# A change to a kernel

A Trainium2 kernel in raw Bass. Each change is traced through the code before it is run; then its result is given, and at the end why.

## The inputs

From the reference program:

~~~python
D_MODEL = 1024
BATCH = 1
SEQ = 256
DEPTH = 2
RET_HEADS = 4
RET_DK = 64
RET_DV = 128
RET_CHUNK = 128
RET_THETA = 10000.0
DSA_HEADS = 8
DSA_KV_HEADS = 2
DSA_DH = 64
DSA_ROT = DSA_DH // 4
ROPE_THETA = 500000.0
IDX_HEADS = 4
IDX_DH = 64
IDX_ROT = IDX_DH // 4
TOPK_MAX = 256
Q_BLOCK = 128
GLA_HEADS = 4
GLA_DK = 64
GLA_DV = 128
GLA_RANK = 16
GLA_TAU = 16.0
GLA_CHUNK = 64
N_BRANCH = 3
RMS_EPS = 1e-6
RET_W = RET_HEADS * RET_DV
DSA_W = DSA_HEADS * DSA_DH
GLA_W = GLA_HEADS * GLA_DV
IN_WIDTH = sum(w for _, w in IN_SPLITS)
CTX_LEN = 256
GRID_W = 64
ROPE_BASE = 10000.0
NORM_EPS = 1e-6
NEG_INF = -1e30
A_HEADS = 8
A_KV_HEADS = 2
A_HEAD_DIM = 64
A_WIDTH = A_HEADS * A_HEAD_DIM
A_KV_WIDTH = A_KV_HEADS * A_HEAD_DIM
WINDOW = 128
A_BLOCK = 128
B_GROUPS = 8
B_WIDTH = D_MODEL // 2
B_GROUP_DIM = B_WIDTH // B_GROUPS
CHUNK = 128
EVEN_MIX = A_WIDTH + B_WIDTH
EVEN_IN = A_WIDTH + 2 * A_KV_WIDTH + 2 * B_WIDTH + EVEN_MIX
C_HEADS = 16
C_NOPE = 64
C_ROPE = 32
C_V = 64
def setup_inputs(seed=0):
    out = dict(first_inputs(seed))
    for name, value in second_inputs(seed + 1).items():
        if name != "x":
            out[name + "_2"] = value
    return out
def setup_inputs(seed=0):
    import zlib
    import numpy as np
    out = dict(_drawn_inputs(seed))
    spreads = {}
    factors = {'pre_norm': 5.281,
     'post_norm': 8.0,
     'gla_w_lr': 8.0,
     'gla_b_lr': 8.0,
     'w_br_dsa': 3.219,
     'ctx_2': 3.865,
     'norm_g_2': 4.465,
     'b_ada_2': 4.242,
     'sink0_2': 8.0,
     'gm_ln_g_2': 8.0,
     'gm_ln_b_2': 8.0,
     'gm_bs_2': 8.0,
     'q_norm_2': 8.0,
     'w_qb_2': 2.836,
     'kv_norm_2': 8.0}
    for name, (base, spread) in spreads.items():
        noise = np.random.default_rng([zlib.crc32(name.encode()), seed]).standard_normal(out[name].shape)
        drawn = base * np.exp(spread * noise) if base else spread * noise
        out[name] = __import__('jax').numpy.asarray(drawn.astype(out[name].dtype))
    for name, factor in factors.items():
        out[name] = (out[name] * factor).astype(out[name].dtype)
    return out
~~~

## The kernel

This version passes the check below. Parts that the changes do not touch are left out, as marked.

~~~python
from contextlib import ExitStack
import numpy as np
import concourse.bass as bass
from concourse import mybir
from concourse.alu_op_type import AluOpType as ALU
F32 = mybir.dt.float32
F32R = mybir.dt.float32r
I32 = mybir.dt.int32
U8 = mybir.dt.uint8
ACT = mybir.ActivationFunctionType
AX = mybir.AxisListType.X
P = 128
D = 1024
KD = D // P
S = 256
TT = S // P
# ... lines 17 to 22 left out
RING = 3
SLOT = 4096
# ... lines 25 to 33 left out
MERGES = 6
# ... lines 35 to 42 left out
SLOT1 = {_n: _s for _n, _, _s in RING1}
# ... lines 44 to 66 left out
E_WIDE = ("e_g0", "e_g1", "e_o0", "e_o1")
# ... lines 68 to 102 left out
    def __init__(self, units, before=None):
# ... lines 104 to 228 left out
def build(nc, x, weights, cols, k1, gmask, ident_in, wlr, context, k2, gate_in, out):
    ctx = ExitStack()
    with ctx:
# ... lines 232 to 240 left out
        ring_low = first_of("ring_low", [P, RING, SLOT], F32R)
        ring = sb("ring", [P, RING, SLOT])
        X = first_of("X", [P, TT + CT, D])
        sb("x_rows", [P, TT, D])
        xhi1 = sb("xhi1", [P, KD, S], F32R)
# ... lines 246 to 268 left out
        xlo1 = sb1("xlo1", [P, KD, S], F32R)
        merge_high = first_of("merge_high", [P, KD, 512], F32R)
# ... lines 271 to 294 left out
        out_high = first_of("out_high", [P, 2, KD, 512], F32R)
# ... lines 296 to 314 left out
        glaT = dsaqkv[:].rearrange("p t c -> p (t c)")[:, 0:1024].rearrange("p (k s) -> p k s", k=4)
# ... lines 316 to 377 left out
        ova = sbo("ova", [P, NT, D])
# ... lines 379 to 381 left out
        y_hi, y_lo = xhi1, hT2_low[:, :, S:2 * S]
# ... lines 383 to 408 left out
        def event(name):
            if name not in E_:
                E_[name] = sem(name)
            return E_[name]
        pro = Units([(f"{s}ada{m}", (2, 3, 0, 1)[m]) for m in range(SHIFTS) for s in ("s_", "")])
        lay1 = []
        for l in range(DEPTH):
            lay1.append(Units(units_of_layer1(l), lay1[-1] if lay1 else pro))
        le = Units(units_of_layer_e(), lay1[-1])
# ... lines 418 to 421 left out
        PLAIN = [(l, m) for l in range(DEPTH) for m in range(MERGES) if not summed_on_pe(l, m)]
# ... lines 423 to 425 left out
        def chunk2(name):
            return [n for n, _, _ in CH2].index(name)
        SLOT2 = {name: (BASE2 + at) % RING for name, _, at in CH2}
        BEFORE1 = [sum(m % RING == p for m in range(SHIFTS)) for p in range(RING)]
        PER1 = [sum(p == q for q in SLOT1.values()) for p in range(RING)]
        BEFORE2 = [BEFORE1[p] + DEPTH * PER1[p] for p in range(RING)]
        def arrived1(eng, name, l):
            p = SLOT1[name]
            at = [n for n, _ in CH1].index(name)
            eng.wait_ge(slot_full[p], 16 * (BEFORE1[p] + l * PER1[p] + sum(SLOT1[n] == p for n, _ in CH1[:at + 1])))
        def previous1(name):
            at = [n for n, _ in CH1].index(name)
            return [n for n, _ in CH1[:at] if SLOT1[n] == SLOT1[name]][-1:]
        def landed_count(name):
            return BEFORE2[SLOT2[name]] + sum(SLOT2[n] == SLOT2[name] for n, _, _ in CH2[:chunk2(name) + 1])
        def arrived2(eng, name):
            eng.wait_ge(slot_full[SLOT2[name]], 16 * landed_count(name))
        def previous(name):
            return [n for n, _, _ in CH2[:chunk2(name)] if SLOT2[n] == SLOT2[name]][-1:]
# ... lines 445 to 447 left out
        def step_heads(g):
            t, heads = E_UNITS[2 * g]
            return t, slice(heads[0], E_UNITS[2 * g + 1][1][-1] + 1)
        def e_which(name):
            return 2 if name[3] == "g" else 3
        def out_piece(h, i):
# ... lines 454 to 459 stand in the diff
        def piece1(q):
            name, i, _ = PIECES1[q]
            return name, i, ring[:, SLOT1[name], i * PIECE:(i + 1) * PIECE]
        def merge_piece(m, i):
            slot = SLOT1[f"merge{m}"]
            c = slice(i * 1024, (i + 1) * 1024)
            return ring[:, slot, c], merge_high[:, 2 * i:2 * i + 2, :].rearrange("p k c -> p (k c)"), ring_low[:, slot, c]
        def merge_count(l, m, i):
            return 4 * (sum(MERGES - f for f in SPLIT_FROM[:l]) + m - SPLIT_FROM[l]) + i + 1
        def next_half(l, g):
            n = g - 5
            m, t = n // 2, n % 2
            return (m, t) if SPLIT_FROM[l] <= m < MERGES and n >= 0 else None
        def piece1_used(eng, q, l):
            if q + 1 in ENDS1:
                name, i, _ = PIECES1[q]
                filled(eng, lay1[l], ("gq", "gk")[i // 4] if name == "gla_qk" else f"{name}1")
            else:
                eng.wait_ge(event("piece1_used"), l * INNER1 + (q + 1 - sum(e <= q for e in ENDS1)))
        def piece(q):
            name, i = E_SPLIT[q // SPLIT_PIECES], q % SPLIT_PIECES
            c = slice(i * 1024, (i + 1) * 1024)
            return name, i, ring[:, SLOT2[name], c], ring_low[:, SLOT2[name], c]
        def wide_piece(j, i):
            c = slice(i * 1024, (i + 1) * 1024)
            slot = SLOT2[E_WIDE[j]]
            if E_WIDE[j] == "e_g1" and i < 2:
                return ring[:, slot, c], whi[:, i, :], ring_low[:, slot, c]
            buf = wide_late if j == len(E_WIDE) - 1 else wide
            return (ring[:, slot, c], buf[:, 2 * i:2 * i + 2, :].rearrange("p k c -> p (k c)"), ring_low[:, slot, c])
        def last_piece(q):
            h, i = q // 4, q % 4
            slot = SLOT2[f"o_o{h}"]
            c = slice(i * 1024, (i + 1) * 1024)
            if h == 0:
                whole = ring_low[:, SLOT2["adah5"], c]
            else:
                whole = wide[:, 4 + 2 * i:6 + 2 * i, :].rearrange("p k c -> p (k c)") if i < 2 else evv_high[:, i - 2, :]
            return ring[:, slot, c], whole, ring_low[:, slot, c]
# ... lines 499 to 516 left out
        def filled(eng, u, name):
            b, n = u.count(name)
            eng.wait_ge(bank_full[b], n + 1)
            return bank[b]
        def emptied(eng, u, name):
            b, n = u.count(name)
            eng.wait_ge(bank_free[b], n + 2)
# ... lines 524 to 529 left out
        def _(sp):
            def load(n, slot, width):
                sp.dma_start(ring[:, slot, 0:width], weights[n][:, 0:width]).then_inc(slot_full[slot], 16)
            sp.dma_start(col[:], cols).then_inc(event("col_in"), 16)
            for c in range(RING):
                load(c, c, CH0[c][1])
                if c == 1:
                    sp.dma_start(X[:, 0:TT, :], x.rearrange("(t p) d -> p t d", p=P)).then_inc(event("x_in"), 16)
            for c in range(RING, len(CH0)):
                filled(sp, pro, f"s_ada{c - RING}")
                load(c, c % RING, CH0[c][1])
            for l in range(DEPTH):
                for c, (name, width) in enumerate(CH1):
                    if c < RING and l == 0:
                        filled(sp, pro, f"s_ada{len(CH0) - RING + c}")
                    elif c < RING:
                        filled(sp, lay1[l - 1], ("out00", "out10", "out11")[c])
                    for old in previous1(name):
                        if old in SPLIT1:
                            sp.wait_ge(event("lo1_ready"), l * len(PIECES1) + SPLIT1[old])
                        elif old.startswith("ada") and not summed_on_pe(l, int(old[3])):
                            sp.wait_ge(event("ada_sum"), sum_number(l, int(old[3])))
                        else:
                            filled(sp, lay1[l], last1(old))
                    slot = SLOT1[name]
                    sp.dma_start(ring[:, slot, 0:width],
                                 weights[l * len(CH1) + (len(CH0) + c)][:, 0:width]).then_inc(slot_full[slot], 16)
                    if name == "merge5":
                        filled(sp, lay1[l], "do1")
                        sp.dma_start(gate_bias, gate_in[2 * l]).then_inc(event("gate_in"), 16)
                        sp.dma_start(post_row, gate_in[2 * l + 1]).then_inc(event("gate_in"), 16)
            last2 = {name: (le, "gs3" if name == "e_ws" else "s_" + name if name[0] == "a" else
                            f"eout{NT - 1}{name[3]}" if name[2] == "o" else
# ... lines 563 to 569 stand in the diff
                    filled(sp, lay1[-1], ("out00", "out10", "out11")[c])
                for old in previous(name):
                    if old.startswith("adah"):
                        sp.wait_ge(event("ada_sum"), SUMS1 + int(old[4]) - 3)
                    else:
                        filled(sp, last2[old][0], last2[old][1])
                load(BASE2 + c, SLOT2[name], width)
                if name == "o_q":
                    filled(sp, le, f"eout{NT - 1}0")
                    sp.dma_start(gate_bias2, gate_in[2 * DEPTH]).then_inc(event("gate_in"), 16)
                if c == RING - 1:
                    sp.wait_ge(event("x_ready"), (DEPTH + 1) * TT)
                    sp.dma_start(kk[:], k2[:, 0:N_K2]).then_inc(event("kk_in"), 16)
            sp.wait_ge(event("x2_ready"), NT)
            sp.dma_start(fing, k2[:, N_K2:N_K2 + D]).then_inc(event("fing_in"), 16)
            for t in range(TT):
                sp.wait_ge(event("out_left"), t + 1)
                sp.dma_start(out[0, t * P:(t + 1) * P, 0:512], Y2[:, t, 0:512]).then_inc(stored, 16)
            sp.wait_ge(stored, 16 * 2 * TT)
# ... lines 589 to 591 left out
        def _(pe):
# ... lines 593 to 598 left out
            def ada_rows(u, name, slot):
                ps = begin(u, "s_" + name)
                for k in range(KD):
                    g = k % 4
                    mm = pe.matmul(ps[GROUP * g:GROUP * (g + 1), :], cst[:, k, :], ring[:, slot, k * 512:(k + 1) * 512],
# ... lines 604 to 616 left out
            def ada1(l, m):
                if summed_on_pe(l, m):
                    ada(lay1[l], f"ada{m}", msum[m % 2])
                else:
                    ada_summed(lay1[l], f"ada{m}", msum[m % 2], sum_number(l, m))
# ... lines 622 to 629 left out
            def project(u, name, slot, t, width):
                ps = begin(u, name)
                for k in range(KD):
                    mm = pe.matmul(ps[:, 0:width], hT[:, k, t * P:(t + 1) * P],
                                   ring[:, slot, k * width:(k + 1) * width],
                                   start=(k == 0), stop=(k == KD - 1))
                done(u, name, mm)
            def project_split(name, l, part=None):
                for q, (n, i, width) in enumerate(PIECES1):
                    if n != name or (part is not None and part != i // (KD // 2)):
                        continue
                    if i == 0:
                        for t in range(TT):
                            begin(lay1[l], f"{name}{t}")
                    pe.wait_ge(event("lo1_ready"), l * len(PIECES1) + (q + 1))
                    rows = PIECE // width
                    for t in range(TT):
                        o = bank[lay1[l].at[f"{name}{t}"][0]]
                        for j in range(rows):
                            k = i * rows + j
                            hi, low = xhi1[:, k, t * P:(t + 1) * P], xlo1[:, k, t * P:(t + 1) * P]
                            at = slice(j * width, (j + 1) * width)
# ... lines 652 to 701 left out
            for l in range(DEPTH):
# ... lines 703 to 706 left out
                slot = landed("idx")
# ... lines 708 to 852 left out
                def merge_half(m, t):
                    for i in (2 * t, 2 * t + 1):
                        pe.wait_ge(event("merge_low"), merge_count(l, m, i))
                        for r in range(TT):
                            o = begin(u, f"merge{m}{r}") if i == 0 else bank[u.at[f"merge{m}{r}"][0]]
                            for k in (2 * i, 2 * i + 1):
                                hi, low = xhi1[:, k, r * P:(r + 1) * P], xlo1[:, k, r * P:(r + 1) * P]
                                whole, rest = merge_high[:, k, :], ring_low[:, SLOT1[f"merge{m}"], k * 512:(k + 1) * 512]
                                for n, (a, b) in enumerate(((hi, whole), (hi, rest), (low, whole))):
                                    mm = pe.matmul(o[:, :], a, b, start=(k == 0 and n == 0), stop=(k == KD - 1 and n == 2))
                            if i == 3:
                                done(u, f"merge{m}{r}", mm)
                    if t == 0:
                        mm.then_inc(event("merge_half"), 1)
                def gap(g):
# ... lines 868 to 886 left out
                    if g == 12:
                        turn_branch("glaT", glag, "gla_ready")
# ... lines 889 to 891 left out
                for name in ("ret_g", "dsa_g", "gla_g") + tuple(f"merge{m}" for m in range(MERGES)):
                    split = name[0:5] == "merge" and int(name[5]) >= SPLIT_FROM[l]
                    slot = None if name in SPLIT1 or split else landed(name)
                    for t in range(TT):
                        if name in SPLIT1:
                            project_split(name, l, t)
                        elif split:
                            merge_half(int(name[5]), t)
                        else:
                            project(u, f"{name}{t}", slot, t, 512)
                        gap(g)
                        g += 1
                    if name.startswith("merge"):
                        m = int(name[5])
                        if summed_on_pe(l, m):
                            ada_rows(u, f"ada{m}", landed(f"ada{m}"))
                        if 0 < m <= SHIFTS:
                            ada1(l, m - 1)
# ... lines 910 to 919 stand in the diff
                            done(u, f"br{b}{t}{h}", mm)
                for t in range(TT):
                    pe.wait_ge(event("y_ready"), l * TT + (t + 1))
                    for h in range(2):
                        ps = begin(u, f"yT{t}{h}")
# ... lines 925 to 930 left out
                for t in range(TT):
                    for h in range(2):
                        emptied(pe, u, f"yT{t}{h}")
                    for h in range(2):
                        ps = begin(u, f"out{t}{h}")
                        for k in range(KD):
                            if (t, h, k) == (1, 1, KD // 2):
                                if l + 1 < DEPTH:
                                    turn_x1(l + 1, 0)
                                else:
# ... lines 941 to 947 stand in the diff
                                mm = pe.matmul(ps[:, :], a, b, start=(k == 0 and m == 0), stop=(k == KD - 1 and m == 2))
                        done(u, f"out{t}{h}", mm)
            def landed2(name):
                arrived2(pe, name)
                return SLOT2[name]
            def project_wide(u, name, j, t):
                ps = begin(u, name)
                for k in range(KD):
                    if k % 2 == 0:
                        pe.wait_ge(event("wide_low"), 4 * j + k // 2 + 1)
                    hi, low = xhi[:, k, t * P:(t + 1) * P], xlo[:, k, t * P:(t + 1) * P]
                    at = slice((k % 2) * 512, (k % 2) * 512 + 512)
                    _, whole, rest = wide_piece(j, k // 2)
                    for n, (a, b) in enumerate(((hi, whole[:, at]), (hi, rest[:, at]), (low, whole[:, at]))):
                        mm = pe.matmul(ps[:, :], a, b, start=(k == 0 and n == 0), stop=(k == KD - 1 and n == 2))
                done(u, name, mm)
            def gates_e(j):
                ps = begin(le, f"e_g0{j}")
                for k in range(KD):
# ... lines 967 to 969 left out
                    whole, rest = wide[:, k, j * P:(j + 1) * P], ring_low[:, SLOT2["e_g0"], at:at + P]
                    for n, (a, b) in enumerate(((whole, xhi), (rest, xhi), (whole, xlo))):
                        mm = pe.matmul(ps[:, :], a, b[:, k, :], start=(k == 0 and n == 0), stop=(k == KD - 1 and n == 2))
                done(le, f"e_g0{j}", mm)
            def project2(u, name, slot, t, width):
                ps = begin(u, name)
                for k in range(KD):
                    mm = pe.matmul(ps[:, 0:width], hT2[:, k, t * P:(t + 1) * P],
                                   ring[:, slot, k * width:(k + 1) * width], start=(k == 0), stop=(k == KD - 1))
# ... lines 979 to 989 left out
            slot = landed2("e_kv")
            for i, t in enumerate(E_ORDER):
# ... lines 992 to 994 left out
                project2(u, f"e_kv{t}", slot, t, 256)
            for q in range(len(E_SPLIT) * SPLIT_PIECES):
# ... lines 997 to 1002 left out
                for n, t in enumerate(E_ORDER):
# ... lines 1004 to 1008 left out
                    for k in range(2 * i, 2 * i + 2):
                        at = slice((k % 2) * 512, (k % 2) * 512 + 512)
                        hi, lo_ = xhi[:, k, t * P:(t + 1) * P], xlo[:, k, t * P:(t + 1) * P]
                        whole, rest = whi[:, q % 2, at], piece(q)[3][:, at]
                        for m, (a, b) in enumerate(((hi, whole), (hi, rest), (lo_, whole))):
# ... lines 1014 to 1075 left out
            for g in range(E_STEPS):
# ... lines 1077 to 1104 left out
                if g in E_SPATIAL:
                    slot = landed2("e_ws")
# ... lines 1107 to 1137 left out
            def gates_turned(n):
                slot = landed2(f"o_g{n}")
# ... lines 1140 to 1155 left out
            slot = landed2("o_kvb")
# ... lines 1157 to 1169 left out
            slot = landed2("o_qb")
# ... lines 1171 to 1207 left out
            def project_last(t, i, first, last):
# ... lines 1209 to 1211 left out
                for k in range(first, last):
# ... lines 1213 to 1216 left out
                    _, whole, rest = last_piece(4 * h + k // 2)
                    hi, low = y_hi[:, k, t * P:(t + 1) * P], y_lo[:, k, t * P:(t + 1) * P]
# ... lines 1219 to 1240 left out
        def _(act):
# ... lines 1242 to 1265 left out
            def scale_x1(l, t):
# ... lines 1267 to 1273 left out
                ins.then_inc(free(lay1[l], f"xT{t}0"), 1)
# ... lines 1275 to 1294 left out
            for l in range(DEPTH):
# ... lines 1296 to 1311 left out
                def high(first, last):
                    for q in range(first, last):
# ... lines 1314 to 1318 left out
                        act.activation(whi1[:, q % BUFFERS, :], w, ACT.Copy).then_inc(event("hi1_ready"), 1)
                for t in range(TT):
# ... lines 1321 to 1323 left out
                    act.activation(xhi1[:, :, c], hT[:, :, c], ACT.Copy).then_inc(event("xhi1_ready"), 1)
# ... lines 1325 to 1397 left out
                def merge_halves_high(g):
# ... lines 1399 to 1401 left out
                    if t == 0:
                        arrived1(act, f"merge{m}", l)
                    if m == SPLIT_FROM[l]:
                        filled(act, u, "gla_g1")
                    elif t == 0:
                        act.wait_ge(event("merge_half"), (merge_count(l, m - 1, 0) - 1) // 4 + 1)
                    else:
                        filled(act, u, f"merge{m - 1}1")
                    for i in (2 * t, 2 * t + 1):
                        w, whole, _ = merge_piece(m, i)
                        act.activation(whole, w, ACT.Copy).then_inc(event("merge_high"), 1)
# ... lines 1413 to 1416 left out
                for name in ("ret_g", "dsa_g", "gla_g") + tuple(f"merge{m}" for m in range(MERGES)):
                    for t in range(TT):
                        merge_halves_high(g)
                        if name[0] == "m":
# ... lines 1421 to 1423 left out
                            for r in ((t,) if m < SPLIT_FROM[l] else (0, 1) if t else ()):
                                copy_out(u, f"{name}{r}", G[:, r, m * 512:(m + 1) * 512], func=ACT.Copy if m < 3 else ACT.Sigmoid)
# ... lines 1426 to 1450 left out
                        if g == 12:
                            branch_out("glaT", glaT)
                            for r in range(TT):
                                emptied(act, u, f"merge2{r}")
                                act.activation(G[:, r, 0:1536], G[:, r, 0:1536], ACT.Sigmoid).then_inc(event("g_sig"), 1)
                        if g == 13:
                            branch_out("dsaT", dsaT)
                        g += 1
# ... lines 1459 to 1474 stand in the diff
                        settle()
                        if 2 * t + h:
                            act.wait_ge(event("o_ssq"), (l * TT + t) * 2 + h)
                        act.activation(o_sq, ps[:, :], ACT.Square, accum_out=st[:, 72 + 2 * t + h:73 + 2 * t + h]).then_inc(event("o_ssq"), 1)
                    act.wait_ge(event("o_part"), l * TT + (t + 1))
                    act.wait_ge(event("o_ssq"), (l * TT + t) * 2 + 2)
                    act.activation(st[:, 78 + t:79 + t], st[:, 73 + 2 * t:74 + 2 * t], ACT.Sqrt, scale=1.0 / D,
# ... lines 1482 to 1485 left out
                    elif t == 0:
# ... lines 1487 to 1490 left out
            def copy_rows(u, name, dst, ps, func=ACT.Copy, **more):
                act.activation(dst, ps, func, **more).then_inc(free(u, name), 1)
            u = le
            def rows_high(t):
                emptied(act, u, f"xT{t}0")
                emptied(act, u, f"xT{t}1")
                act.activation(xhi[:, :, t * P:(t + 1) * P], hT2[:, :, t * P:(t + 1) * P], ACT.Copy).then_inc(event("xhi_ready"), 1)
# ... lines 1498 to 1502 left out
            def split_high(q):
                name, i, w, _ = piece(q)
# ... lines 1505 to 1508 left out
                act.activation(whi[:, q % 2, :], w, ACT.Copy).then_inc(event("hi_ready"), 1)
            def wide_high(j, i):
# ... lines 1511 to 1517 left out
                w, whole, _ = wide_piece(j, i)
                act.activation(whole, w, ACT.Copy).then_inc(event("wide_high"), 1)
            def mixed_high(t):
                ps = filled(act, u, f"eyT{t}")
                act.activation(xhi[:, 4:KD, t * P:(t + 1) * P], ps[:, :].rearrange("p (k c) -> p k c", k=4),
                               ACT.Copy).then_inc(event("yhi_ready"), 1)
            def attended_high(t):
                emptied(act, u, f"eo{t}")
                c = slice(t * P, (t + 1) * P)
                act.activation(xhi[:, 0:4, c], egT[:, :, c], ACT.Copy).then_inc(event("ea_high"), 1)
# ... lines 1528 to 1534 left out
            for t in E_ORDER:
                ps = filled(act, u, f"e_kv{t}")
                step(act.activation(eqk[:, t, 512:640], ps[:, 0:P], ACT.Copy))
# ... lines 1538 to 1667 left out
            def last_high(q):
# ... lines 1669 to 1672 left out
                w, whole, _ = last_piece(q)
                act.activation(whole, w, ACT.Copy).then_inc(event("last_high"), 1)
            def values_high(j):
                emptied(act, u, f"mo{j}")
                act.activation(y_hi[:, j, :], hT2[:, j, 0:S], ACT.Copy).then_inc(event("oy_high"), 1)
# ... lines 1678 to 1694 left out
            for t in range(TT):
# ... lines 1696 to 1702 left out
                act.activation(st2[:, 8 + t:9 + t], st2[:, n - 1:n], ACT.Sqrt, scale=1.0 / D,
# ... lines 1704 to 1706 left out
                act.activation(Y2[:, t, 512:1024], Y2[:, t, 512:1024], ACT.Copy,
# ... lines 1708 to 1711 left out
        def _(pool):
# ... lines 1713 to 1718 left out
            whole = ti[:, 0, :].rearrange("p (t c) -> p t c", t=TT)
# ... lines 1720 to 1725 left out
            for dst, quarter in ((sinT, 0.0), (cosT, 0.25)):
# ... lines 1727 to 1732 left out
                for n, part in enumerate(TWO_PI):
                    if n > 0:
                        settle()
                    step(pool.tensor_scalar(whole, turn[:], part, None, ALU.mult))
                    settle()
                    step(pool.tensor_tensor(dst[:], ang[:] if n == 0 else dst[:], whole, ALU.subtract))
# ... lines 1739 to 1745 left out
            for l in range(DEPTH):
                u = lay1[l]
                def rotate(v, half, f0, heads):
# ... lines 1749 to 1755 left out
                    step(pool.tensor_tensor(x1, T[0], T[1], ALU.subtract))
# ... lines 1757 to 1772 left out
                emptied(pool, u, "gk")
                for i in range(1, len(LEVELS)):
                    pool.wait_ge(event("gexp"), l * 8 + i)
                    if i >= 3:
# ... lines 1777 to 1782 stand in the diff
                settle()
                step(pool.tensor_tensor(y1, T[0], T[1], ALU.subtract))
                step(pool.tensor_tensor(y2, T[2], T[3], ALU.add))
            u = le
# ... lines 1787 to 1831 left out
        def _(dve):
# ... lines 1833 to 1851 left out
            def mod_sum(slot, rows, v, bias=None):
                for k in range(KD):
                    w = ring[:, slot, k * 512:(k + 1) * 512]
                    if k == 0 and bias is None:
                        step(dve.tensor_scalar(rows, w, cst[:, k, v:v + 1], None, ALU.mult))
                    elif k == 0:
# ... lines 1858 to 1875 left out
            def norm_x1(l, t):
                dve.wait_ge(event("x_ssq"), l * TT + (t + 1))
                dve.tensor_scalar(st[:, 2 + t:3 + t], st[:, t:t + 1], 1.0 / D, EPS, ALU.mult, ALU.add).then_inc(event("x_var"), 1)
# ... lines 1879 to 1888 left out
            def scale_x1(l, t):
# ... lines 1890 to 1895 left out
                ins.then_inc(free(lay1[l], f"xT{t}1"), 1)
# ... lines 1897 to 1904 left out
            def norm_x2(n, order, parts, part):
                first, last = parts[part]
                dve.wait_ge(event("h2_ssq"), NT * n + last)
# ... lines 1908 to 1925 left out
            for l in range(DEPTH):
# ... lines 1927 to 1938 left out
                def low(first, last):
                    for q in range(first, last):
                        dve.wait_ge(event("hi1_ready"), l * len(PIECES1) + (q + 1))
                        dve.tensor_tensor(wlo1[:, q % BUFFERS, :], piece1(q)[2], whi1[:, q % BUFFERS, :],
                                          ALU.subtract).then_inc(event("lo1_ready"), 1)
                for t in range(TT):
                    dve.wait_ge(event("xhi1_ready"), l * TT + (t + 1))
                    c = slice(t * P, (t + 1) * P)
                    dve.tensor_tensor(xlo1[:, :, c], hT[:, :, c], xhi1[:, :, c], ALU.subtract).then_inc(event("xlo1_ready"), 1)
# ... lines 1948 to 1966 left out
                def scores(t, pieces):
                    n = P * (t + 1)
                    first = 0 if t == 0 else P
# ... lines 1970 to 2054 left out
                def gla_take(i):
                    kind = LEVELS[i]
                    for r in range(2):
                        ps = filled(dve, u, f"g{i}_{r}")
                        if kind == "cross":
                            dve.tensor_copy(AT[:, r, 2], ps[:, 0:2 * P].rearrange("p (j c) -> p j c", j=2)).then_inc(free(u, f"g{i}_{r}"), 1)
# ... lines 2061 to 2069 left out
                        ins.then_inc(free(u, f"g{i}_{r}"), 1)
# ... lines 2071 to 2074 left out
                def chunk_sum(m):
                    if not summed_on_pe(l, m):
                        arrived1(dve, f"ada{m}", l)
# ... lines 2078 to 2080 left out
                        mod_sum(SLOT1[f"ada{m}"], msum[m % 2], conds(l, m)[0], bias)
# ... lines 2082 to 2103 left out
                for name in ("ret_g", "dsa_g", "gla_g") + tuple(f"merge{m}" for m in range(MERGES)):
                    for t in range(TT):
                        if name in SPLIT1:
                            low(48 + 4 * g, min(52 + 4 * g, len(PIECES1)))
                        if next_half(l, g):
                            m, half = next_half(l, g)
                            for i in (2 * half, 2 * half + 1):
                                w, whole, rest = merge_piece(m, i)
                                dve.wait_ge(event("merge_high"), merge_count(l, m, i))
                                dve.tensor_tensor(rest, w, whole, ALU.subtract).then_inc(event("merge_low"), 1)
                        if name[0:5] == "merge" and t == 0 and int(name[5]) > 0:
# ... lines 2115 to 2121 left out
                        for i in (g - 5, g - 4) if g in (5, 7, 9) else ():
                            tq, heads = DSA_UNITS[i]
                            n, nh = P * (tq + 1), len(heads)
                            first = 0 if tq == 0 else P
# ... lines 2126 to 2129 left out
                            dve.scalar_tensor_tensor(lv, ps[:, :].rearrange("p (h n) -> p h n", h=nh), 0.125,
                                                     sc[:, first:first + n].unsqueeze(1).broadcast_to([P, nh, n]),
# ... lines 2132 to 2146 left out
                            filled(dve, u, "do1")
                            dve.wait_ge(event("dexp"), l * 6 + 6)
                            step(dve.reciprocal(st[:, 80:96], sm[:].rearrange("p t h -> p (t h)")))
                            gated("do", st[:, 80:96], 8, dsag, "dsa_ready", 2)
                        g += 1
# ... lines 2152 to 2165 stand in the diff
                for b in range(3):
                    for t in range(TT):
                        for h in range(2):
                            name = f"br{b}{t}{h}"
                            ps = filled(dve, u, name)
                            gv = G[:, t, b * D + h * 512:b * D + h * 512 + 512]
# ... lines 2172 to 2175 left out
                            emptied(dve, u, name)
                            emptied(dve, u, f"br{b - 1}{t}{h}")
                            settle()
                            ins = dve.tensor_tensor(yv, yv, gv, ALU.add)
                            if b == 2 and h == 1:
# ... lines 2181 to 2188 stand in the diff
                        ps = filled(dve, u, f"yT{t}{h}")
# ... lines 2190 to 2200 stand in the diff
                        for i in range(2):
                            emptied(dve, u, f"gb{i}")
                        c = slice(h * 512, (h + 1) * 512)
                        dve.wait_ge(event("o_ssq"), (l * TT + t) * 2 + h + 1)
                        dve.tensor_tensor(Y[:, t, c], ps[:, :], gpb[:, c], ALU.mult).then_inc(free(u, f"out{t}{h}"), 1)
                        if h == 0:
                            dve.tensor_scalar(st[:, 76 + t:77 + t], st[:, 72 + 2 * t:73 + 2 * t], 1.0 / D, EPS,
# ... lines 2208 to 2223 left out
                    elif t == 0:
# ... lines 2225 to 2233 left out
            def add_half(u, name, t, h, v, tmp):
                ps = filled(dve, u, f"{name}{t}{h}")
                c = slice(h * 512, (h + 1) * 512)
# ... lines 2237 to 2243 left out
            def rows_low(i):
                dve.wait_ge(event("xhi_ready"), i + 1)
                c = slice(E_ORDER[i] * P, (E_ORDER[i] + 1) * P)
                dve.tensor_tensor(xlo[:, :, c], hT2[:, :, c], xhi[:, :, c], ALU.subtract).then_inc(event("xlo_ready"), 1)
            def split_low(q):
                _, _, w, rest = piece(q)
                dve.wait_ge(event("hi_ready"), q + 1)
                dve.tensor_tensor(rest, w, whi[:, q % 2, :], ALU.subtract).then_inc(event("lo_ready"), 1)
            def wide_low(j, i):
                dve.wait_ge(event("wide_high"), 4 * j + i + 1)
                w, whole, rest = wide_piece(j, i)
                dve.tensor_tensor(rest, w, whole, ALU.subtract).then_inc(event("wide_low"), 1)
# ... lines 2256 to 2271 left out
            for t in range(NT):
# ... lines 2273 to 2275 left out
                dve.tensor_scalar(evv[:, t, :], evv[:, t, :], st2[:, 12 + t:13 + t], None, ALU.subtract).then_inc(event("ln_c"), 1)
# ... lines 2277 to 2315 left out
            def attended_low(t):
                dve.wait_ge(event("ea_high"), t + 1)
                c = slice(t * P, (t + 1) * P)
                dve.tensor_tensor(xlo[:, 0:4, c], egT[:, :, c], xhi[:, 0:4, c], ALU.subtract).then_inc(event("ea_low"), 1)
# ... lines 2320 to 2330 left out
            def mixed_low(t):
# ... lines 2332 to 2334 left out
                dve.tensor_tensor(xlo[:, 4:KD, c], ps[:, :].rearrange("p (k c) -> p k c", k=4),
                                  xhi[:, 4:KD, c], ALU.subtract).then_inc(free(u, f"eyT{t}"), 1)
# ... lines 2337 to 2470 left out
            def last_low(q):
                w, whole, rest = last_piece(q)
                dve.wait_ge(event("last_high"), q + 1)
                dve.tensor_tensor(rest, w, whole, ALU.subtract).then_inc(event("last_low"), 1)
            def values_low(j):
                dve.wait_ge(event("oy_high"), j + 1)
                dve.tensor_tensor(y_lo[:, j, :], hT2[:, j, 0:S], y_hi[:, j, :], ALU.subtract).then_inc(event("oy_low"), 1)
# ... lines 2478 to 2492 left out
            for t in range(TT):
                for i, (at, width) in enumerate(O_PIECES[t]):
# ... lines 2495 to 2504 left out
                    if i == len(O_PIECES[t]) - 2:
# ... lines 2506 to 2511 left out
                        dve.tensor_scalar(st2[:, 5 + t:6 + t], ssq, 1.0 / D, EPS, ALU.mult, ALU.add).then_inc(event("f_part"), 1)
# ... lines 2513 to 2566 left out
    for name, width, _ in CH2:
# ... lines 2568 to 2647 left out
~~~

## The check

Each version is built for the chip and then run in the instruction-level simulator with its race detector on. The run must end, and the outputs must be finite and agree with the reference within bounds. A version can fail by a data race, a semaphore race, a deadlock, NaN or inf, wrong values, a read of memory that it has not written, or a refusal by the build. The simulator fills memory that was never written with NaN and refuses most reads of bytes that still belong to an earlier tile. The race detector takes semaphore waits and drains, with what follows from them, as order. Queue order serves between TensorE's matmuls and transposes, except in the row-tile case below; on another engine it does not order a compute instruction's write after an earlier compute instruction's read, whatever the distance. It also counts as data races, when nothing orders them, two engines on one PSUM bank and 32-partition quadrant, reads included; two matmuls from different row tiles of one tiling mode into one bank and quadrant; and two Pool instructions in which different Q7 cores both read or both write the same 16 partitions, the cores being counted from each operand's start partition. A wait on an engine's compute instruction covers its earlier compute instructions. Most reads of SBUF or PSUM bytes last written under another tensor's name are refused, padding included.

## Change 1, to the kernel above

~~~diff
--- before.py
+++ after.py
@@ -454,6 +454,11 @@
             slot = SLOT1[f"out{h}"]
             c = slice(i * 1024, (i + 1) * 1024)
             return (ring[:, slot, c], out_high[:, h, 2 * i:2 * i + 2, :].rearrange("p k c -> p (k c)"), ring_low[:, slot, c])
+        def branch_piece(i):
+            slot = SLOT1["br2"]
+            c = slice(i * D, (i + 1) * D)
+            return ring[:, slot, c], merge_high[:, 2 * i:2 * i + 2, :].rearrange("p k c -> p (k c)"), ring_low[:, slot, c]
+        glaT_high, glaT_low = xhi1[:, 0:4, :], xlo1[:, 0:4, :]
         SPLIT1 = {name: q + 1 for q, (name, _, _) in enumerate(PIECES1)}
         ENDS1 = sorted([*SPLIT1.values(), SPLIT1["gla_qk"] - 4])
         INNER1 = len(PIECES1) - len(ENDS1)
@@ -563,7 +568,7 @@
                             f"{name}{NT - 1}" if name[2] == "g" else f"{name}{E_ORDER[-1]}") for name, _, _ in CHE}
             last2.update({n: (lo, unit) for n, unit in (("o_kv", f"o_kv{NT - 1}"), ("o_q", "o_q1"), ("o_kvb", f"ov{NT - 1}1"),
                                                         ("o_qb", "oqb12"), ("o_g0", "o_g01"), ("o_g1", "o_g11"))})
-            filled(sp, lay1[-1], "br111")
+            filled(sp, lay1[-1], "br211")
             sp.dma_start(X[:, TT:NT, :], context.rearrange("(t p) d -> p t d", p=P)).then_inc(event("ctx_in"), 16)
             for c, (name, width, _) in enumerate(CH2):
                 if c < RING:
@@ -910,10 +915,20 @@
                 for b, name in enumerate(("retT", "dsaT", "glaT")):
                     slot = landed(f"br{b}")
                     for t in range(TT):
-                        emptied(pe, u, f"{name}{t}")
+                        if b == 2:
+                            pe.wait_ge(event("gla_low"), l + 1)
+                        else:
+                            emptied(pe, u, f"{name}{t}")
                         for h in range(2):
                             ps = begin(u, f"br{b}{t}{h}")
-                            for k in range(4):
+                            for k in range(4) if b == 2 else ():
+                                pe.wait_ge(event("br_low"), 4 * l + k + 1)
+                                _, whole, rest = branch_piece(k)
+                                hi, low = glaT_high[:, k, t * P:(t + 1) * P], glaT_low[:, k, t * P:(t + 1) * P]
+                                c = slice(h * 512, (h + 1) * 512)
+                                for m, (a, w) in enumerate(((hi, whole), (hi, rest), (low, whole))):
+                                    mm = pe.matmul(ps[:, :], a, w[:, c], start=(k == 0 and m == 0), stop=(k == 3 and m == 2))
+                            for k in range(4) if b < 2 else ():
                                 mm = pe.matmul(ps[:, :], branchT[b][:, k, t * P:(t + 1) * P],
                                                ring[:, slot, k * D + h * 512:k * D + h * 512 + 512],
                                                start=(k == 0), stop=(k == 3))
@@ -941,7 +956,10 @@
                                     turn_x2(le, 1, E_ORDER[0])
                                     turn_x2(le, 2, E_ORDER[1])
                             if k % 2 == 0 and t == 0:
-                                pe.wait_ge(event("out_low"), 8 * l + 4 * h + k // 2 + 1)
+                                if h == 1 and k >= 4:
+                                    pe.wait_ge(event("out_low_far"), 2 * l + k // 2 - 1)
+                                else:
+                                    pe.wait_ge(event("out_low"), 6 * l + 4 * h + k // 2 + 1)
                             hi, low = y_high[:, k, t * P:(t + 1) * P], xlo1[:, k, t * P:(t + 1) * P]
                             whole, rest = out_high[:, h, k, :], ring_low[:, slots[h], k * 512:(k + 1) * 512]
                             for m, (a, b) in enumerate(((hi, whole), (hi, rest), (low, whole))):
@@ -1459,16 +1477,29 @@
                     if name.startswith("merge") and summed_on_pe(l, int(name[5])):
                         m = int(name[5])
                         ada_out(u, f"ada{m}", msum[m % 2], f"ada{m - 2}" if m > 1 else None)
-                for h in range(2):
-                    arrived1(act, f"out{h}", l)
-                    for i in range(4):
+                filled(act, u, f"merge{MERGES - 1}1")
+                for t in range(TT):
+                    emptied(act, u, f"glaT{t}")
+                act.activation(glaT_high, glaT, ACT.Copy).then_inc(event("gla_high"), 1)
+                arrived1(act, "br2", l)
+                for i in range(4):
+                    w, whole, _ = branch_piece(i)
+                    act.activation(whole, w, ACT.Copy).then_inc(event("br_high"), 1)
+                def out_high_of(h, first, last):
+                    if first == 0:
+                        arrived1(act, f"out{h}", l)
+                    for i in range(first, last):
                         w, whole, _ = out_piece(h, i)
                         act.activation(whole, w, ACT.Copy).then_inc(event("out_high"), 1)
+                out_high_of(0, 0, 4)
+                out_high_of(1, 0, 2)
                 for t in range(TT):
                     for h in range(2):
                         ps = filled(act, u, f"yT{t}{h}")
                         act.activation(y_high[:, 4 * h:4 * h + 4, t * P:(t + 1) * P], ps[:, :].rearrange("p (k c) -> p k c", k=4),
                                        ACT.Copy).then_inc(event("y_high_ready"), 1)
+                    if t == 0:
+                        out_high_of(1, 2, 4)
                 for t in range(TT):
                     for h in range(2):
                         ps = filled(act, u, f"out{t}{h}")
@@ -1777,6 +1808,10 @@
                         for r in range(2):
                             filled(pool, u, f"g{i - 2}_{r}")
                     pool.tensor_tensor(KL[:, i % 2], gkT[:], E[i % 2], ALU.mult).then_inc(event("gkl"), 1)
+                for i in range(2, 4):
+                    w, whole, rest = out_piece(1, i)
+                    pool.wait_ge(event("out_high"), 8 * l + 4 + i + 1)
+                    pool.tensor_tensor(rest, w, whole, ALU.subtract).then_inc(event("out_low_far"), 1)
             def rotate2(x1, x2, y1, y2, c, s, T):
                 for q, (a, b) in enumerate(((x1, c), (x2, s), (x2, c), (x1, s))):
                     step(pool.tensor_tensor(T[q], a, b, ALU.mult))
@@ -2152,14 +2187,19 @@
                     if name.startswith("merge"):
                         m = int(name[5])
                         if m == MERGES - 1:
+                            dve.wait_ge(event("gla_high"), l + 1)
+                            dve.tensor_tensor(glaT_low, glaT, glaT_high, ALU.subtract).then_inc(event("gla_low"), 1)
                             chunk_sum(m)
                         if 0 < m <= SHIFTS:
                             mod_out(u, f"ada{m - 1}", m - 1, l + 1, conds(l, m - 1))
-                def out_rest(h):
-                    for i in range(4):
-                        w, whole, rest = out_piece(h, i)
-                        dve.wait_ge(event("out_high"), 8 * l + 4 * h + i + 1)
-                        dve.tensor_tensor(rest, w, whole, ALU.subtract).then_inc(event("out_low"), 1)
+                def out_rest(h, i):
+                    w, whole, rest = out_piece(h, i)
+                    dve.wait_ge(event("out_high"), 8 * l + 4 * h + i + 1)
+                    dve.tensor_tensor(rest, w, whole, ALU.subtract).then_inc(event("out_low"), 1)
+                def branch_rest(i):
+                    w, whole, rest = branch_piece(i)
+                    dve.wait_ge(event("br_high"), 4 * l + i + 1)
+                    dve.tensor_tensor(rest, w, whole, ALU.subtract).then_inc(event("br_low"), 1)
                 dve.wait_ge(event("g_sig"), l * 2 + 2)
                 emptied(dve, u, f"merge{MERGES - 1}0")
                 emptied(dve, u, f"merge{MERGES - 1}1")
@@ -2181,8 +2221,13 @@
                                 ins.then_inc(event("y_ready"), 1)
                             else:
                                 step(ins)
-                    if b == 1:
-                        out_rest(0)
+                            if (b, t, h) == (1, 0, 1):
+                                branch_rest(0)
+                            elif (b, t, h) == (1, 1, 0):
+                                for i in range(1, 4):
+                                    branch_rest(i)
+                            elif b == 2 and 2 * t + h < 3:
+                                out_rest(0, 2 * t + h)
                 for t in range(TT):
                     for h in range(2):
                         dve.wait_ge(event("y_high_ready"), (l * TT + t) * 2 + h + 1)
@@ -2190,11 +2235,14 @@
                         c = slice(t * P, (t + 1) * P)
                         dve.tensor_tensor(xlo1[:, 4 * h:4 * h + 4, c], ps[:, :].rearrange("p (k c) -> p k c", k=4),
                                           y_high[:, 4 * h:4 * h + 4, c], ALU.subtract).then_inc(free(u, f"yT{t}{h}"), 1)
+                    if t == 0:
+                        out_rest(0, 3)
                     for h in range(2) if t == 0 else ():
                         ps = filled(dve, u, f"gb{h}")
                         c = slice(h * 512, (h + 1) * 512)
                         dve.tensor_tensor(gpb[:, c], ps[:, :], post_row[:, c], ALU.mult).then_inc(free(u, f"gb{h}"), 1)
-                out_rest(1)
+                for i in range(2):
+                    out_rest(1, i)
                 for t in range(TT):
                     for h in range(2):
                         ps = filled(dve, u, f"out{t}{h}")
~~~

### Trace

1. The hunks in order.
 - Helpers: `branch_piece(i)` gives `ring` slot br2 columns i*1024 to (i+1)*1024, the matching 1024 values of `merge_high`, and `ring_low` at the same slot and columns. `glaT_high`, `glaT_low` are the first four k-rows of `xhi1`, `xlo1`.
 - SP: the context load waits for br211 instead of br111.
 - PE: br2 becomes three products per k, gated by `gla_low` and `br_low`. The out matmuls wait on `out_low` (6 per layer) and `out_low_far` (2 per layer).
 - ACT: writes `glaT_high` and the br2 whole parts; out1 pieces 2 and 3 move after the first yT row.
 - Pool: subtracts out1 pieces 2 and 3.
 - DVE: writes `glaT_low` and the br2 rests; the out rests are spread out.

2. Shapes. `glaT` is rearranged to 4 x 256 per partition; `xhi1[:, 0:4, :]` is 4 x 256. Two k-rows of `merge_high` are 2 x 512 = 1024 = D. Old br2 read column `k * D + h * 512`; new piece k starts at k*D and `w[:, c]` takes h*512 to h*512+512. Four pieces end at 4096 = SLOT. Each matmul has a 128-column stationary part and 512 output columns, one bank. Start falls at k=0, m=0 and stop at k=3, m=2, so one group of twelve fills the bank. The indices agree.

3. Does ACT overwrite `xhi1` while merge matmuls still read it? ACT does `filled(act, u, f"merge{MERGES - 1}1")` first, and merge51 is the last merge unit on PE. A wait on PE's instruction covers the earlier ones. DVE's earlier read of `xhi1` fed `xlo1`, which those matmuls used, so it is ordered too.

4. Is `glaT` complete when ACT reads it? `emptied(act, u, f"glaT{t}")` for both t is the condition PE used before its old read. DVE's read follows `gla_high`, hence those waits. `glaT` is written by `branch_out` at g == 12, before this point.

5. `glaT_low` lands in `xlo1`, read by merge matmuls. DVE waits `gla_high` at l+1; ACT reached it only after merge51. PE then waits `gla_low` l+1, one increment per layer: 1 and 2. Later DVE overwrites `xlo1` with the yT rests behind `filled(dve, u, f"yT{t}{h}")`; yT is after br211 on PE, so the br2 reads are over.

6. Could DVE's new wait before `chunk_sum(m)` deadlock? DVE needs `gla_high`, hence merge51. Merge51 needs the `merge_low` pieces of m = 5: `next_half` gives n = g - 5, so n = 10 and 11 at g = 15 and 16, before this wait. The printed ACT code in between is `copy_out` and `ada_out`; the latter needs PE's `ada_rows`, not DVE's sum of chunk 5. `mod_out` runs only for m up to SHIFTS, before m = 5. The exact chunk order in CH1 is left out, but nothing printed makes merge51 need that sum.

7. `merge_high` reuse. ACT writes after merge51, so PE's reads are over; DVE's reads for the merge rests preceded those matmuls. `br_high` runs 4l+1 to 4l+4, one writer. In the next layer merge high parts are written after `filled(act, u, "gla_g1")`, later than br2. What `merge_high` overlays is in lines 271 to 294, left out; whether y or another buffer live during br2 lies there cannot be read off.

8. `ring_low` is written at the identical slot and columns as `ring`, and the `first_of` naming suggests the same bytes. Does this hurt br2? ACT reads the raw piece and increments `br_high`; DVE waits `4 * l + i + 1`, reads raw and writes the rest at the same columns. PE reads only `whole` and `rest` for b == 2. If the buffers are separate, merge51 also orders the older `ring_low` readers. Names match: the rest is written and read as `ring_low`, the raw part arrives by DMA as `ring`.

9. Reloading. Within a layer SP waits on the last unit of the old chunk, or for the next layer on out00, out10, out11. Each of those follows br211 on PE, which followed `br_low` of all four pieces. For out1, PE waits `out_low_far` at t=0, h=1, before out11, so Pool's reads and writes are done before reloading that waits for out11.

10. Progress through br. DVE does `branch_rest(0)` after (1,0,1), then pieces 1 to 3 after (1,1,0). ACT needs br2 landed; that load precedes the out loads on which ACT waits afterwards. PE needs the rests only at br2, after br111. The rest of b = 1 does not need ACT's out parts. At b = 2 DVE waits out_high 8l+1 to 8l+3 after the first three tiles. If out0 sat in br2's slot, this might wait for br211. The next layer's waits out00, out10, out11 fit slots br2, out0, out1 in that order: the chunk allowed after out00 cannot overwrite out0, whose second row is used in out10. So out0 is not behind br2 by that reading.

11. Counts for out. ACT increments `out_high` as out0 0..3 (8l+1..4), out1 0,1 (5,6), out1 2,3 (7,8). DVE waits 8l+4h+i+1, Pool 8l+7 and 8l+8. DVE increments `out_low` six times: PE waits 6l+1..4 for h=0 and 6l+5, 6l+6 for h=1, k=0,2. For k=4 and 6 `2 * l + k // 2 - 1` gives 2l+1, 2l+2. In layer 1: 7..12 and 3, 4. Each semaphore has one incrementing engine. All close.

12. Order around yT. ACT does yT00 and yT01, then out1 2,3, then the t=1 row. PE needs out1's far part only after all yT units. DVE waits `out_high` 8l+4 for `out_rest(0, 3)`, which ACT issued before yT. No cycle.

13. Pool. The new loop stands inside `for l`, after the gexp loop. Pool then blocks until layer l's out; its next work is for layer l+1 or le, which comes after. Operands are all SBUF, with no PSUM, which the Trainium skill forbids to GpSimd; all start at partition 0, so each core stays on its own partitions. An in-place elementwise subtract reads each element before writing it there. The dtypes are those DVE uses in the same expression; the Trainium skill does not say whether Pool may write float32r, and the pool line writing `KL` has an unprinted dtype. `whole` is rebound, but its earlier use as a view of `ti` ended before the layer loop.

14. The context load. Why br211? If X's extra two tiles overlay `xhi1`, which its size of 2048 values fits, the last reader is now br2 through `glaT_high`. Br211 covers PE's reads, and through `gla_low` DVE's and ACT's too. SP has issued every layer load before this wait, so it cannot hold br2 back.

15. Values: three products of high and low parts replace one fp32 product, as for the merges and out. The dropped low-by-low term is small.

16. Weighing. No printed fault was found. The riskiest access is the br2 whole part in `merge_high`: its old readers close by the ACT wait on merge51, while its overlays stay unseen. Next is Pool's float32r write. Counts, names and waits agree, so a pass is forecast.

Verdict before the run: it passes the check (chance of passing: 77 in 100).

### Result

The version passed the check. It also gave the right result on a Trainium2 chip.

## Why change 1 passed

A near version failed with a data race:

~~~text
RaceCondition: Single-core race (core 0)
WRITE(X) without proper synchronization with prior op READ(xhi1) which is PE instruction #2334, but this WRITE is only synchronized with PE instructions through #2332. The current op is SDMA packets on HWDGE queue of SP (qSPDynamicHW) engines 0,1,2,3,4,5,6,7,8,9,10,11,12,13,14,15 (#64 on engine 0).
Prior Instruction I-3191 :  PE Matmult out=[dt.float32@bank4_set:[[512, 128], [1, 512]]] in=[dt.float32r@ring_low_set+4096:[[12288, 128], [1, 512]], dt.float32r@xhi1_set:[[2048, 128], [1, 128]]] start_tensor_calc=False stop_tensor_calc=False tile_size=(128, 128) tile_position=(0, 0) 
[cut]
~~~

From that version to this one:

~~~diff
--- before.py
+++ after.py
@@ -569,5 +569,5 @@
             last2.update({n: (lo, unit) for n, unit in (("o_kv", f"o_kv{NT - 1}"), ("o_q", "o_q1"), ("o_kvb", f"ov{NT - 1}1"),
                                                         ("o_qb", "oqb12"), ("o_g0", "o_g01"), ("o_g1", "o_g11"))})
-            filled(sp, lay1[-1], "br111")
+            filled(sp, lay1[-1], "br211")
             sp.dma_start(X[:, TT:NT, :], context.rearrange("(t p) d -> p t d", p=P)).then_inc(event("ctx_in"), 16)
             for c, (name, width, _) in enumerate(CH2):
~~~

The easiest place to break is the context load. `glaT_high, glaT_low = xhi1[:, 0:4, :], xlo1[:, 0:4, :]` gives `xhi1` a new last reader: the br2 matmuls. The SP load into `X[:, TT:NT, :]` covers those bytes, as the message shows by naming a WRITE(X) against a READ(xhi1). Before the change, `xhi1`'s printed readers ahead of this load ended with the merges, so br111 was late enough.

The near version differs only in `filled(sp, lay1[-1], "br111")`. There the load was ordered with PE only through #2332, while #2334 still read `xhi1` with a rest operand from `ring_low`. The read has the shape of a `(hi, rest)` product of br2, likely in its first group.

Here SP waits for br211. `done(u, f"br{b}{t}{h}", mm)` puts that signal on the last br2 matmul, and a wait on an engine's compute instruction covers its earlier compute instructions, a rule of the check. ACT's write and DVE's read of `glaT_high` are covered through `gla_low`, on which PE waited.

The other reuse, `merge_high` and the low half of `xlo1`, is held by `filled(act, u, f"merge{MERGES - 1}1")`, since DVE writes `glaT_low` only after `gla_high`.

The trace in hindsight. The forecast was right. Step 14 decided it: it supposed that X overlays `xhi1` and found br211 late enough; the message confirms the overlay. Step 9 is false in "Each of those follows br211 on PE, which followed": "those" takes in the last unit of an old chunk, `last1(old)`, and for the chunks that the loads before br2 replace, that unit comes before br211. The step also leaves out SP's waits on `lo1_ready` and `ada_sum` in the loop over `previous1(name)`. The sentence holds for out00, out10 and out11. Step 10 rested on a guess about slots, and steps 6 and 7 on left-out CH1 and overlay lines. The run settles for the simulator the `merge_high` overlays, the slot order and Pool's float32r write; the chip run gave the right result too.

To carry over. When a change parks new operands in a buffer whose bytes another tensor's DMA later overwrites, see that the DMA's wait covers every instruction that reads the new operands, and move it later if it does not.
